# A change to a kernel

A Trainium2 kernel in Tile. Each change is traced through the code before it is run; then its result is given, and at the end why.

## The inputs

From the reference program:

~~~python
D_MODEL = 2048
BATCH = 1
SEQ = 256
DEPTH = 1
GRID_W = 64
CTX_LEN = 256
EPS = 1e-6
MLA_HEADS = 8
MLA_NOPE = 128
MLA_ROPE = 64
MLA_V = 128
MLA_Q_RANK = 512
MLA_KV_RANK = 512
MLA_SCALE = (MLA_NOPE + MLA_ROPE) ** -0.5
ROPE_BASE = 10000.0
NA_HEADS = 4
NA_HEAD_DIM = 128
NA_KH = 8
NA_KW = 16
NA_SCALE = NA_HEAD_DIM ** -0.5
FN_GROUPS = 4
FN_CH = 128
MLA_WIDTH = MLA_HEADS * MLA_V
NA_WIDTH = NA_HEADS * NA_HEAD_DIM
FN_WIDTH = FN_GROUPS * FN_CH
MIX_WIDTH = MLA_WIDTH + NA_WIDTH + FN_WIDTH
IN_SPLITS = (MLA_Q_RANK, MLA_KV_RANK, MLA_ROPE, NA_WIDTH, NA_WIDTH, NA_WIDTH, FN_WIDTH)
IN_COLS = sum(IN_SPLITS)
D_FF = 5632
CONV_W = 3
Q_BLOCK = 128
kernel_name = 'hybrid_mla_natten_fnet_convffn_prefix'
_drawn_inputs = setup_inputs
def setup_inputs(seed: int = 0) -> dict:
    key = jax.random.key(seed)
    ks = jax.random.split(key, 24)
    D = D_MODEL
    def nrm(k, shape, scale):
        return jax.random.normal(k, shape, jnp.float32) * scale
    return {
        'x': nrm(ks[0], (BATCH, SEQ, D), 1.0),
        'c': nrm(ks[1], (BATCH, D), 1.0),
        'ctx': nrm(ks[2], (BATCH, CTX_LEN, D), 1.0),
        'c_ctx': nrm(ks[3], (D,), 1.0),
        'w_mod': nrm(ks[4], (DEPTH, D, 6 * D), D ** -0.5),
        'b_mod': nrm(ks[5], (DEPTH, 6 * D), 0.02),
        'g_attn': 1.0 + nrm(ks[6], (DEPTH, D), 0.02),
        'g_ffn': 1.0 + nrm(ks[7], (DEPTH, D), 0.02),
        'w_in': nrm(ks[8], (DEPTH, D, IN_COLS), D ** -0.5),
        'g_q': 1.0 + nrm(ks[9], (DEPTH, MLA_Q_RANK), 0.02),
        'w_uq': nrm(ks[10], (DEPTH, MLA_Q_RANK, MLA_HEADS * (MLA_NOPE + MLA_ROPE)), MLA_Q_RANK ** -0.5),
        'g_kv': 1.0 + nrm(ks[11], (DEPTH, MLA_KV_RANK), 0.02),
        'w_ukv': nrm(ks[12], (DEPTH, MLA_KV_RANK, MLA_HEADS * (MLA_NOPE + MLA_V)), MLA_KV_RANK ** -0.5),
        'na_rpb': nrm(ks[13], (DEPTH, NA_HEADS, 2 * NA_KH - 1, 2 * NA_KW - 1), 0.1),
        'w_fnet': nrm(ks[14], (DEPTH, FN_GROUPS, FN_CH, FN_CH), FN_CH ** -0.5),
        'w_out': nrm(ks[15], (DEPTH, MIX_WIDTH, D), MIX_WIDTH ** -0.5),
        'w_up': nrm(ks[16], (DEPTH, D, 2 * D_FF), D ** -0.5),
        'conv_w': nrm(ks[17], (DEPTH, CONV_W, 2 * D_FF), CONV_W ** -0.5),
        'conv_b': nrm(ks[18], (DEPTH, 2 * D_FF), 0.02),
        'w_down': nrm(ks[19], (DEPTH, D_FF, D), D_FF ** -0.5),
        'g_final': 1.0 + nrm(ks[20], (D,), 0.02),
    }
def setup_inputs(seed=0):
    import zlib
    import numpy as np
    out = dict(_drawn_inputs(seed))
    spreads = {}
    factors = {'g_attn': 8.0,
     'g_ffn': 3.832,
     'g_q': 8.0,
     'g_kv': 8.0,
     'na_rpb': 8.0,
     'conv_b': 4.87,
     'g_final': 2.891}
    for name, (base, spread) in spreads.items():
        noise = np.random.default_rng([zlib.crc32(name.encode()), seed]).standard_normal(out[name].shape)
        drawn = base * np.exp(spread * noise) if base else spread * noise
        out[name] = __import__('jax').numpy.asarray(drawn.astype(out[name].dtype))
    for name, factor in factors.items():
        out[name] = (out[name] * factor).astype(out[name].dtype)
    return out
~~~

## The kernel

This version passes the check below. Parts that the changes do not touch are left out, as marked.

~~~python
from contextlib import ExitStack
import concourse.bass as bass
import concourse.tile as tile
from concourse import mybir
from concourse._compat import with_exitstack
F32 = mybir.dt.float32
F32R = mybir.dt.float32r
AF = mybir.ActivationFunctionType
ALU = mybir.AluOpType
AX = mybir.AxisListType
PSUM = bass.MemoryType.PSUM
P = 128
D = 2048
KT = 16
SEQ = 256
CTX = 256
EPS = 1e-6
MLA_SCALE = 192 ** -0.5
NA_SCALE = 128 ** -0.5
NEG = -1.0e30
N_FF = 44
DMA_AHEAD = 2
M2_LAG = 3
SUM_LAG = 6
CQ_AT = (3, 4, 5)
N_A, G1_CUT = 7, 2
UP_FIRST = 2
UP_PLAIN = 8
H_AT = 2
LOOK_A = 2
LOOK_O = 4
RATES = dict(A=0.17, V=0.45, B=0.2, NA=0.16, F=0.135, FN=0.464, MLA=0.292, O=0.226, UP=0.132, DN=0.428)
SWAP16 = [(i + 16) % 32 for i in range(32)]
def _columns(*parts):
    at, o = {}, 0
    for n, w in parts:
        at[n] = (o, o + w)
        o += w
    return at, o
SM, SM_W = _columns(("ident", 128), ("c1", 16), ("gq", 4), ("gkv", 4), ("gffn", 16), ("bsh2", 16), ("bsc2", 16),
                    ("conv", 352))
SA, SA_W = _columns(("c2", 32), ("bm1", 64), ("ga", 32))
@with_exitstack
def block_kernel(ctx: ExitStack, tc: tile.TileContext, a, out):
    nc = tc.nc
    act, dve, pe, pool, sync = nc.scalar, nc.vector, nc.tensor, nc.gpsimd, nc.sync
    const = ctx.enter_context(tc.tile_pool(name="const", bufs=1))
    sp = ctx.enter_context(tc.tile_pool(name="sp", bufs=1))
    pp = ctx.enter_context(tc.tile_pool(name="pp", bufs=1, space=PSUM))
    cnt = [0]
    def nm(s):
        cnt[0] += 1
        return f"{s}_{cnt[0]}"
    def b8(shape, dt=F32, s="b8"):
        return sp.tile(shape, dt, tag="b8", bufs=12, name=nm(s))
    def h8(shape, dt=F32, s="h8"):
        return sp.tile(shape, dt, tag="h8", bufs=4, name=nm(s))
    def b2(shape=(P, 512), dt=F32, s="b2"):
        return sp.tile(list(shape), dt, tag="b2", bufs=5, name=nm(s))
    def b1(shape=(P, 256), dt=F32, s="b1"):
        return sp.tile(list(shape), dt, tag="b1", bufs=4, name=nm(s))
    def tiny(w, s="ty"):
        return sp.tile([P, w], F32, tag=f"ty{8 if w <= 8 else 32}", bufs=16 if w <= 8 else 3, name=nm(s))
    def bank(s="ps"):
        return pp.tile([P, 512], F32, tag="ps", bufs=8, name=nm(s))
    sm = const.tile([P, SM_W], F32, name="sm")
    sa = sp.tile([P, SA_W], F32, tag="wm2", bufs=4, name="sa")
    act.dma_start(sa, a["small_a"])
    def smv(n):
        return sm[:, SM[n][0] : SM[n][1]] if n in SM else sa[:, SA[n][0] : SA[n][1]]
    ident = smv("ident")
    rope = const.tile([P, 2, SEQ], F32, name="rope")
    ones_r = const.tile([P, P], F32R, name="ones_r")
    dve.memset(ones_r.bitcast(F32), 1.0)
    ones = ones_r.bitcast(F32)
    mhalf = const.tile([P, 8], F32, name="mhalf")
    dve.memset(mhalf, -0.5)
    idt = const.tile([P, P], F32, name="idt")
    pool.affine_select(idt, ones, [[1, P]], ALU.is_equal, 0.0, base=0, channel_multiplier=-1)
    cs = sp.tile([P, KT, 32], F32, tag="acc", bufs=3, name="cs")
    dve.memset(cs, 0.0)
    act.activation(cs[:, :, 0:2], smv("c2").rearrange("p (k j) -> p k j", j=2), AF.Silu)
    c1 = const.tile([P, KT], F32, name="c1")
    def rstd(dst, ssq, n):
        w = ssq.shape[-1]
        v = tiny(w, "v")
        dve.tensor_scalar(v, ssq, 1.0 / n, EPS, ALU.mult, ALU.add)
        pool.tensor_tensor(dst, v, mhalf[:, :w], ALU.pow)
    def mm3(ps, lH, lL, rH, rL, first, last, skip=False):
        pe.matmul(ps, lH, rH, start=first, stop=False, skip_group_check=skip)
        pe.matmul(ps, lH, rL, start=False, stop=False, skip_group_check=skip)
        ins = pe.matmul(ps, lL, rH, start=False, stop=last, skip_group_check=skip).ins
        paced(3 * rH.shape[-1])
        return ins
    def paced(n):
        pace[1] += pace[0] * n * 0.427e-3
        if pace[1] >= 1:
            pace[1] -= 1
            fill()
    def split(H, L, src, scale=None):
        if scale is None:
            act.copy(H, src)
            return dve.tensor_tensor(L, src, H.bitcast(F32), ALU.subtract).ins
        else:
            act.activation(H, src, AF.Identity, bias=0.0, scale=scale)
            return dve.scalar_tensor_tensor(L, src, scale, H.bitcast(F32), ALU.mult, ALU.subtract).ins
    order = []
    for g in range(KT):
        order += [("m", g, 0), ("m", g, 1)] + [("A", g // 2)] * (1 - g % 2)
    order += [("V", i) for i in range(4)] + [("B", i) for i in range(2)]
    for j in range(6):
        order += [("B", 2 + j)] * (j < 4) + [("B", 6 + i) for i in range(3) if CQ_AT[i] == j]
    order += [("B", 9)] + [("F", i) for i in range(4)]
    order += [("uq", 0), ("uk", 0), ("uv", 0), ("uq", 1), ("uk", 1), ("uq", 2), ("uk", 2), ("uq", 3), ("uk", 3), ("uv", 1)]
    order += [("o", i) for i in range(16)]
    chunks = [(0, 16), (16, 12), (28, 8), (36, 8)]
    for lo, n in chunks:
        order += [("u", 2 * j + s) for j in range(lo, lo + n) for s in range(2)]
        order += [("d", (lo // 4 + q) * 4 + nb) for nb in range(4) for q in range(n // 4)]
    src = {"m": ("wm1", 2048), "A": ("wA", 1792), "V": ("wV", 2048), "B": ("wB", 2048), "F": ("wF", 2048),
           "uq": ("uq", 1536), "uk": ("uk", 1024), "uv": ("uv", 2048), "o": ("wo", 2048), "u": ("wup", 2048),
           "d": ("wdn", 2048)}
    raws, hls, late_half = {}, {}, []
    recent, last_split, last_dma = [None], [None], [None]
    pace = [0.0, 0.0]
    look = [4]
    ahead = [DMA_AHEAD]
    first_up = [("u", n) for n in range(2 * UP_FIRST)]
    quarters = []
    for key in order:
        if key == first_up[0]:
            quarters += [(k, i) for i in range(4) for k in first_up]
        elif key[0] != "m" and key not in first_up:
            quarters += [(key, i) for i in range(4)]
    lo, n = chunks[-1]
    kept = [("d", (lo // 4 + q) * 4 + 3) for q in range(n // 4 - 1)]
    st = [0, 0]
    def quarter(key):
        if key in kept:
            return b8([P, 2, 512], F32R, s="hk")
        return sp.tile([P, 2, 512], F32R, tag="hl", bufs=6, name=nm("hl"))
    def emit_dma(upto):
        while st[0] <= min(upto, len(order) - 1):
            key = order[st[0]]
            name, w = src[key[0]]
            idx = key[1] * 2 + key[2] if key[0] == "m" else key[1]
            raw = b8([P, 2048], s="raw")
            if key[0] == "A":
                sync.dma_start(raw[:, : w // 2], a[name][idx, :, : w // 2])
                late_half.append((raw[:, w // 2 : w], a[name][idx, :, w // 2 :]))
            else:
                last_dma[0] = sync.dma_start(raw[:, :w], a[name][idx]).ins
                if late_half and key[0] == "m" and key[2] == 1:
                    sync.dma_start(*late_half.pop())
            raws[key] = raw
            st[0] += 1
    def raw_tile(key, ahead):
        emit_dma(order.index(key) + ahead)
        return raws.pop(key)
    def take(key, i):
        n = quarters.index((key, i))
        while st[1] <= min(n + look[0], len(quarters) - 1):
            k, q = quarters[st[1]]
            if st[1] > n and order[order.index(k) - 1][0] == "m" and q == 0:
                break
            emit_dma(order.index(k) + ahead[0])
            o, hs = (896 * (q // 2) + 512 * (q % 2), 512 - 128 * (q % 2)) if k[0] == "A" else (
                q * src[k[0]][1] // 4, src[k[0]][1] // 4)
            t = quarter(k)
            with ExitStack() as held:
                if k == ("A", 0):
                    for made in x_made if q < 2 else (hx_made[-1], hmade[-1]):
                        held.enter_context(tc.issue_after(made))
                ins = split(t[:, 0, :hs], t[:, 1, :hs], raws[k][:, o : o + hs])
            hls[k, q] = recent[0] = t
            last_split[0] = ins
            if q == 3:
                raws.pop(k)
            st[1] += 1
        return hls.pop((key, i))
    def take4(key):
        return [take(key, i) for i in range(4)]
    b2v = const.tile([P, 2, KT], F32, name="b2v")
    gates = {}
    KIND = ("g", "sh", "sc", "g")
    M2 = [(blk, kt) for blk in (0, 1, 4, 5, 2, 3, 6, 7) for kt in range(KT)]
    m2 = {"dma": 0, "acc": 0, "t": {}, "due": None, "age": 0}
    def m2_dma(n):
        if m2["dma"] >= len(M2):
            return
        with ExitStack() as held:
            if m2["dma"] < 4 or m2["dma"] >= 96:
                hold = pool.tensor_copy(tiny(1, "hold"), recent[0][:, 1, 0:1].bitcast(F32)).ins
                held.enter_context(tc.issue_after(hold))
            for i in range(m2["dma"], min(m2["dma"] + n, len(M2))):
                blk, kt = M2[i]
                w = sp.tile([P, 1024], F32, tag="wm2", bufs=4, name=nm("wm2"))
                pool.dma_start(w, a["wm2"][blk * 16 + kt])
                m2["t"][i] = w
        m2["dma"] = min(m2["dma"] + n, len(M2))
    def m2_acc(flush=False):
        with tc.issue_after(last_split[0]):
            while m2["acc"] < m2["dma"] - (0 if flush else M2_LAG):
                i = m2["acc"]
                blk, kt = M2[i]
                w = m2["t"].pop(i)
                if kt == 0:
                    m2["a"] = sp.tile([P, 1024], F32, tag="acc", bufs=3, name=nm("acc"))
                    dve.tensor_scalar(m2["a"], w, c1[:, 0:1], None, ALU.mult)
                else:
                    dve.scalar_tensor_tensor(m2["a"], w, c1[:, kt : kt + 1], m2["a"], ALU.mult, ALU.add)
                m2["acc"] += 1
                if kt == KT - 1:
                    m2_end(blk, m2["a"])
    def m2_end(blk, acc):
        if KIND[blk // 2] != "g":
            m2["due"], m2["age"] = (blk, acc), SUM_LAG
            return
        H, L = [sp.tile([P, 1024], F32R, tag="acc", bufs=3, name=nm("acl")) for _ in range(2)]
        split(H, L, acc)
        m2["due"], m2["age"] = (blk, (H, L)), 0
    def m2_sum(now=False):
# ... lines 223 to 226 left out
        if KIND[blk // 2] != "g":
            ps = bank()
            for j in range(8):
                pe.matmul(ps[:, 2 * j : 2 * j + 2], v[:, j * P : (j + 1) * P], ones[:, 0:2], start=True, stop=True)
            o = "sh sc".split().index(KIND[blk // 2])
            dve.tensor_copy(b2v[:, o, 8 * (blk % 2) : 8 * (blk % 2) + 8],
                            ps[:, 0:16].rearrange("p (j o) -> p j o", o=2)[:, :, 0])
            return
        if blk % 2 == 0:
            gates[blk // 6] = b8([P, D], s="gate")
            sync.dma_start(gates[blk // 6], a["bgate"][blk // 6 : blk // 6 + 1, :].broadcast_to((P, D)))
        for h in range(2):
# ... lines 239 to 244 left out
    def fill():
        m2_sum()
        m2_acc(m2["dma"] == len(M2))
        m2_dma(1)
    def fill_to(n):
        while m2["acc"] < n:
            fill()
        m2_sum(True)
    xT = [b8([P, 4, 512], s="xT") for _ in range(4)]
    ssrx = const.tile([P, 16], F32, name="ssrx")
    ssx, sst, rx = ssrx[:, 0:8], ssrx[:, 8:12], ssrx[:, 12:16]
    xt = []
    for t in range(4):
        x_ = h8([P, D], s="x")
        for h in range(2):
            sync.dma_start(x_[:, h * 1024 : (h + 1) * 1024],
                           (a["x"] if t < 2 else a["ctx"])[(t % 2) * P : (t % 2 + 1) * P, h * 1024 : (h + 1) * 1024])
        xt.append(x_)
    emit_dma(order.index(("m", 1, 1)))
    hmade, hx_made, g1_last, m_mm, x_made = [], [], [], [], []
    def x_in():
        for t in range(4):
            for h in range(2):
                junk = sp.tile([P, 1024], F32, tag="acc", bufs=3, name=nm("junk"))
                last = act.activation(junk, xt[t][:, h * 1024 : (h + 1) * 1024], AF.Square,
                                      accum_out=ssx[:, 2 * t + h : 2 * t + h + 1]).ins
                for m in (2 * h, 2 * h + 1):
                    ps = bank()
                    for k in range(4):
                        kt = 4 * m + k
                        pe.transpose(ps[:, k * P : (k + 1) * P], xt[t][:, kt * P : (kt + 1) * P], idt)
                    copied = dve.tensor_copy(xT[m][:, :, t * P : (t + 1) * P], ps.rearrange("p (k q) -> p k q", k=4)).ins
        x_made.extend([last, copied])
        with tc.issue_after(last):
            act.dma_start(sm, a["small"])
    rxb = b2(s="rxb")
    def x_rms():
        sv = ssx.rearrange("p (t h) -> p t h", h=2)
        with tc.issue_after(x_made[1]):
            dve.tensor_tensor(sst, sv[:, :, 0], sv[:, :, 1], ALU.add)
        rstd(rx, sst, D)
        dgs = b2(s="dgx")
        r = dve.tensor_tensor(dgs.rearrange("p (t q) -> p t q", t=4),
                              idt.rearrange("p (o q) -> p o q", o=1).broadcast_to((P, 4, P)),
                              rx.rearrange("p (t o) -> p t o", o=1).broadcast_to((P, 4, P)), ALU.mult)
        x_made[1] = r.ins
        ps = bank()
        with tc.issue_after(m_mm[0]):
            x_made.append(pe.matmul(ps, ones, dgs, start=True, stop=True).ins)
        x_made[0] = act.copy(rxb, ps).ins
    hx, hc = [None] * 4, [None] * 4
    wt = {}
    bm1 = smv("bm1").rearrange("p (g s j) -> p g s j", g=KT, s=2)
    ga = smv("ga").rearrange("p (g j) -> p g j", g=KT)
    ms = bank("ms")
    def mod1_mm(g):
        with ExitStack() as held:
            if g:
                held.enter_context(tc.issue_after(g1_last[-1]))
            for q in range(2):
                w = raw_tile(("m", g, q), 6)
                w = w.rearrange("p (k n) -> p k n", k=8)
                for k in range(8):
                    r = 32 * (k % 4)
                    ins = pe.matmul(ms[r : r + 32, 0:256], cs[:, 8 * q + k, :], w[:, k, :], start=(q == 0 and k < 4),
                                    stop=(q == 1 and k >= 4), tile_position=(0, r)).ins
                m_mm.append(ins)
        sb = b1(s="part")
        act.copy(sb, ms[:, 0:256])
        return sb
    def mod1_h(kt, sb):
        with ExitStack() as held:
            for made in g1_last[-1:] if kt else x_made[1:]:
                held.enter_context(tc.issue_after(made))
            for s in range(2):
                pe.transpose(ms[:, 256 + s * P : 256 + (s + 1) * P], sb[:, s * P : (s + 1) * P], idt)
            t = tiny(4, "mt")
            tv = t.rearrange("p (s j) -> p s j", s=2)
            quarters_ = ms[:, 256:512].rearrange("p (s r c) -> p s c r", s=2, r=4)[:, :, 0:2, :]
            dve.tensor_reduce(tv, quarters_, AX.X, ALU.add)
        dve.tensor_tensor(tv, tv, bm1[:, kt], ALU.add)
        dve.scalar_tensor_tensor(tv[:, 1], tv[:, 1], 1.0, ga[:, kt], ALU.add, ALU.mult)
        m = kt // 4
        xk = xT[m][:, kt % 4, :]
        with ExitStack() as held:
            if kt:
                held.enter_context(tc.issue_after(hmade[-1]))
            dve.tensor_tensor(xk, xk, rxb, ALU.mult)
        if hx[m] is None:
            hx[m] = h8([P, 2, 4, SEQ], F32R, s="hx")
            hc[m] = b8([P, 2, 4, SEQ], F32R, s="hc")
        for j, hh in enumerate((hx, hc)):
            xs = xT[m][:, kt % 4, j * SEQ : (j + 1) * SEQ]
            A, B = tv[:, 1, j : j + 1], tv[:, 0, j : j + 1]
            H, L = hh[m][:, 0, kt % 4, :], hh[m][:, 1, kt % 4, :]
            h32 = b1(s="h32")
            hmade.append(dve.tensor_scalar(h32, xs, A, B, ALU.mult, ALU.add).ins)
            hx_made.append(act.activation(H, xs, AF.Identity, bias=B, scale=A).ins)
            dve.tensor_tensor(L, h32, H.bitcast(F32), ALU.subtract)
    def hsl(hh, kt, lo=0, n=SEQ):
        t = hh[kt // 4]
        return t[:, 0, kt % 4, lo : lo + n], t[:, 1, kt % 4, lo : lo + n]
    def g1(kt, tiles):
        for i in tiles:
            if i in (0, 4):
                wt["A"] = take(("A", kt // 2), 2 * (kt % 2) + i // 4)
            w, c0 = wt["A"], (i % 4) * P
            lH, lL = w[:, 0, c0 : c0 + P], w[:, 1, c0 : c0 + P]
            mm3(accs[i][:, :SEQ], lH, lL, *hsl(hx, kt), first=(kt == 0), last=(kt == KT - 1), skip=True)
            g1_last.append(mm3(accs[i][:, SEQ:], lH, lL, *hsl(hc, kt), first=False, last=(kt == KT - 1), skip=True))
    x_in()
    sb0 = mod1_mm(0)
    x_rms()
    accs = [bank(f"g1_{i}") for i in range(N_A)]
    for g in range(KT):
        if g == 0:
            mod1_h(0, sb0)
            continue
        if g == 1:
            g1(0, range(0, 4))
            with tc.issue_after(hx_made[-1]):
                act.dma_start(rope, a["rope"])
                act.activation(c1, smv("c1"), AF.Silu)
            pace[0] = RATES["A"]
        sb = mod1_mm(g)
        n = 5 if g == 1 else G1_CUT
        g1(g - 1, range(4 if g == 1 else 0, n))
        mod1_h(g, sb)
        g1(g - 1, range(n, N_A))
    g1(KT - 1, range(N_A))
    knH, knL = b8([P, 4, 512], F32R, s="knH"), b8([P, 4, 512], F32R, s="knL")
    ckv = b8([P, 4, 512], s="ckv")
    def ckv_evac(i, ps):
        act.copy(ckv[:, i, :], ps)
    for i in range(4):
        split(knH[:, i, :], knL[:, i, :], accs[i])
    for i in range(3):
        ckv_evac(i, accs[4 + i])
    def proj_T(key, ps, both, part=None):
        for kt in range(*((0, KT), (0, KT // 2), (KT // 2, KT))[0 if part is None else part + 1]):
            k = kt % 4
            if k == 0:
                t = take(key, kt // 4)
            lH, lL = t[:, 0, k * P : (k + 1) * P], t[:, 1, k * P : (k + 1) * P]
            mm3(ps[:, :SEQ], lH, lL, *hsl(hx, kt), first=(kt == 0), last=(kt == KT - 1), skip=True)
            if both:
                mm3(ps[:, SEQ:], lH, lL, *hsl(hc, kt), first=False, last=(kt == KT - 1), skip=True)
    def proj_N(kind, toks):
        pss = [bank() for _ in toks]
        for q in range(4):
            for k in range(4):
                kt = 4 * q + k
                t = take((kind, q), k)
                rH, rL = t[:, 0, :], t[:, 1, :]
                for ps, (hh, tt) in zip(pss, toks):
                    lH, lL = hsl(hh, kt, tt * P, P)
                    mm3(ps, lH, lL, rH, rL, kt == 0, kt == KT - 1)
        return pss
    pace[0] = RATES["V"]
    vnH, vnL = b8([P, 4, 512], F32R, s="vnH"), b8([P, 4, 512], F32R, s="vnL")
    for i, ps in enumerate(proj_N("V", [(hx, 0), (hx, 1), (hc, 0), (hc, 1)])):
        split(vnH[:, i, :], vnL[:, i, :], ps)
    pace[0] = RATES["B"]
    ps = bank()
    proj_T(("B", 0), ps, True)
    ckv_evac(3, ps)
    krH = const.tile([P, 512], F32R, name="krH")
    krL = const.tile([P, 512], F32R, name="krL")
    halves = [slice(0, 64), slice(64, 128)]
    def rope_T(ps, limbs):
        sw, r = b1(s="sw"), b1(s="rr")
        dve.stream_shuffle(sw, ps, SWAP16)
        dve.tensor_tensor(r, ps, rope[:, 0, :], ALU.mult)
        dve.tensor_tensor(sw, sw, rope[:, 1, :], ALU.mult)
        dve.tensor_tensor(r, r, sw, ALU.add)
        limbs(r)
    def qr_limbs(q):
        def limbs(src):
            for i, hs in enumerate(halves):
                act.copy(q[hs, i, 2, :], src[hs])
            for i, hs in enumerate(halves):
                dve.tensor_tensor(q[halves[1 - i], i, 2, :], src[hs], q[hs, i, 2, :].bitcast(F32), ALU.subtract)
        return limbs
    ps = bank()
    proj_T(("B", 1), ps, True)
    rope_T(ps[:, :SEQ], lambda r: split(krH[:, :SEQ], krL[:, :SEQ], r))
    split(krH[:, SEQ:], krL[:, SEQ:], ps[:, SEQ:])
    def kv_rms():
        ssk = b2(s="ssk")
# ... lines 434 to 438 left out
        ps = bank()
# ... lines 440 to 448 left out
    def kv_norm(dgs):
        ps = bank()
        pe.matmul(ps, ones, dgs, start=True, stop=True)
        kvH, kvL = b8([P, 4, 512], F32R, s="kvH"), b8([P, 4, 512], F32R, s="kvL")
        gkv = smv("gkv")
        for i in range(4):
            dve.scalar_tensor_tensor(ckv[:, i, :], ckv[:, i, :], gkv[:, i : i + 1], ps, ALU.mult, ALU.mult)
            split(kvH[:, i, :], kvL[:, i, :], ckv[:, i, :])
        return kvH, kvL
    mix = [None] * 4
    def mixt(m):
        if mix[m] is None:
            mix[m] = b8([P, 2, 4, SEQ], F32R, s="mix")
        return mix[m]
    def softmax(S, e, scale_ap=None):
        mx, total, inv = tiny(1, "mx"), tiny(1, "sm"), tiny(1, "rs")
        dve.tensor_reduce(mx, S, AX.X, ALU.max)
        if scale_ap is None:
            dve.tensor_scalar(mx, mx, -1.0, None, ALU.mult)
        else:
            dve.tensor_scalar(mx, mx, scale_ap, -1.0, ALU.mult, ALU.mult)
        act.activation(e, S, AF.Exp, bias=mx, scale=1.0 if scale_ap is None else scale_ap, accum_out=total)
        dve.reciprocal(inv, total)
        act.activation(e, e, AF.Copy, bias=0.0, scale=inv)
        return e
    def pt_stage(e, PT, qt):
        ps = bank()
        for k in range(4):
            pe.transpose(ps[:, k * P : (k + 1) * P], e[:, k * P : (k + 1) * P], ident)
        pv = ps.rearrange("p (k q) -> p k q", k=4)
        split(PT[:, 0, :, qt * P : (qt + 1) * P], PT[:, 1, :, qt * P : (qt + 1) * P], pv)
    def pv_stage(PT, vH, vL, head, m, j):
        ps = bank()
        for k in range(4):
            mm3(ps[:, :SEQ], vH[:, k, head * P : (head + 1) * P], vL[:, k, head * P : (head + 1) * P], PT[:, 0, k, :],
                PT[:, 1, k, :], k == 0, k == 3)
        split(mixt(m)[:, 0, j, :], mixt(m)[:, 1, j, :], ps[:, :SEQ])
    cq = b8([P, 2, 4, SEQ], F32R, s="cq")
    ssq = const.tile([P, SEQ], F32, name="ssq")
    gq = smv("gq")
    def cq_unit(i, part):
        if part == 0:
            wt["cq"] = bank()
        ps = wt["cq"]
# ... lines 493 to 495 left out
        if i == 0:
            act.activation(ssq, ps[:, :SEQ], AF.Square)
        else:
            sq = b1(s="sqq")
            act.activation(sq, ps[:, :SEQ], AF.Square)
            dve.tensor_tensor(ssq, ssq, sq, ALU.add)
        split(cq[:, 0, i, :], cq[:, 1, i, :], ps[:, :SEQ], gq[:, i : i + 1])
    def na_scores(h):
        es = []
        T = b2((P, 2, SEQ), s="T")
        for qt, r in [(qt, r) for qt in range(2) for r in range(2)]:
            lo = (3 - (2 * qt + r)) * 64
            with tc.issue_after(last_dma[0]):
                sync.dma_start(T[r * 64 : (r + 1) * 64, qt, :], a["T"][:, h, lo : lo + 256])
        for qt in range(2):
            ps = bank()
            mm3(ps, qn[:, 0, h, qt * P : (qt + 1) * P], qn[:, 1, h, qt * P : (qt + 1) * P], knH[:, h, :], knL[:, h, :],
                True, True)
            s = b2(s="S")
            dve.scalar_tensor_tensor(s[:, :SEQ], ps[:, :SEQ], NA_SCALE, T[:, qt, :], ALU.mult, ALU.add)
            act.activation(s[:, SEQ:], ps[:, SEQ:], AF.Copy, bias=0.0, scale=NA_SCALE)
            es.append(softmax(s, s))
        return es
    pace[0] = RATES["NA"]
    qn = b8([P, 2, 4, SEQ], F32R, s="qn")
    es, PTs = {}, {}
    for j in range(6):
# ... lines 523 to 533 left out
        if 1 <= j < 5:
            PT = PTs[j - 1] = b8([P, 2, 4, SEQ], F32R, s="PT")
# ... lines 536 to 542 left out
    def fn_prep():
        t = b8([P, 1792], s="dft")
        act.dma_start(t, a["dft"])
        fn["cs"], fn["w"] = b8([P, 2, 1024], F32R, s="cs"), b8([P, 2, 768], F32R, s="cw")
        split(fn["w"][:, 0, :], fn["w"][:, 1, :], t[:, 1024:])
        split(fn["cs"][:, 0, :], fn["cs"][:, 1, :], t[:, :1024])
    def fn_m():
        w = fn["w"]
        M = fn["M"] = h8([P, 2, 2, 512], F32R, s="M")
        for i in range(2):
            ps = bank()
            c0 = i * 128
            mm3(ps, w[:, 0, c0 : c0 + 128], w[:, 1, c0 : c0 + 128], w[:, 0, 256:], w[:, 1, 256:], True, True)
            split(M[:, 0, i, :], M[:, 1, i, :], ps)
    def fn_dft(g):
        cs_ = fn["cs"]
        ps = bank()
        for t in range(2):
            mm3(ps, f[:, 0, t, g * P : (g + 1) * P], f[:, 1, t, g * P : (g + 1) * P], cs_[:, 0, t * 512 : (t + 1) * 512],
                cs_[:, 1, t * 512 : (t + 1) * 512], t == 0, t == 1)
        AB = fn[g] = b8([P, 2, 512], F32R, s="AB")
        split(AB[:, 0, :], AB[:, 1, :], ps)
    def fn_out(g):
        M, AB = fn["M"], fn[g]
        ps = bank()
        for i in range(2):
            mm3(ps[:, :SEQ], M[:, 0, i, g * P : (g + 1) * P], M[:, 1, i, g * P : (g + 1) * P],
                AB[:, 0, i * SEQ : (i + 1) * SEQ], AB[:, 1, i * SEQ : (i + 1) * SEQ], i == 0, i == 1)
        split(mixt(3)[:, 0, g, :], mixt(3)[:, 1, g, :], ps[:, :SEQ])
# ... lines 572 to 575 left out
    for i, ps in enumerate(proj_N("F", [(hx, 0), (hx, 1)])):
        split(f[:, 0, i, :], f[:, 1, i, :], ps)
    rq = const.tile([P, 2], F32, name="rq")
    ps = bank()
# ... lines 580 to 586 left out
    def v_proj(hh, ts):
        if 0 in ts:
            wt[hh] = take4(("uv", hh))
            vt[hh] = b8([P, 4, 512], F32R, s="vH"), b8([P, 4, 512], F32R, s="vL")
        hl, (vH, vL) = wt[hh], vt[hh]
        for t in ts:
            ps = bank()
            for k in range(4):
                mm3(ps, kvH[:, k, t * P : (t + 1) * P], kvL[:, k, t * P : (t + 1) * P], hl[k][:, 0, :], hl[k][:, 1, :],
                    k == 0, k == 3)
            split(vH[:, t, :], vL[:, t, :], ps)
    def q_proj(p):
        hl = take4(("uq", p))
        q = qh[p] = h8([P, 2, 3, SEQ], F32R, s="qh")
        for i in (2, 0, 1):
            ps = bank()
            for k in range(4):
                w, c0 = hl[k], i * 128
                mm3(ps[:, :SEQ], w[:, 0, c0 : c0 + 128], w[:, 1, c0 : c0 + 128], cq[:, 0, k, :], cq[:, 1, k, :],
                    k == 0, k == 3)
            if i < 2:
                split(q[:, 0, i, :], q[:, 1, i, :], ps[:, :SEQ])
            else:
                rope_T(ps[:, :SEQ], qr_limbs(q))
    def k_proj(p, i):
        if i == 0:
            wt["k"] = take4(("uk", p))
            kh[p] = h8([P, 2, 2, 512], F32R, s="kh")
        hl = wt["k"]
        ps = bank()
        for k in range(4):
            w, c0 = hl[k], i * 128
            mm3(ps, w[:, 0, c0 : c0 + 128], w[:, 1, c0 : c0 + 128], kvH[:, k, :], kvL[:, k, :], k == 0, k == 3)
        split(kh[p][:, 0, i, :], kh[p][:, 1, i, :], ps)
    def mla_scores(h):
        p, i = h // 2, h % 2
        q, kk = qh[p], kh[p]
        es = []
        for qt in range(2):
            ps = bank()
            qs = slice(qt * P, (qt + 1) * P)
            mm3(ps, q[:, 0, i, qs], q[:, 1, i, qs], kk[:, 0, i, :], kk[:, 1, i, :], True, False)
            pe.matmul(ps, q[:, i, 2, qs], krH, start=False, stop=False)
            pe.matmul(ps, q[:, i, 2, qs], krL, start=False, stop=True)
            es.append(softmax(ps, b2(s="e"), rq[:, qt : qt + 1]))
        return es
    wo_ps = {}
    def wo_unit(nb, q, ks=range(4), t_outer=False):
        if q == 0:
            wo_ps[nb] = [bank() for _ in range(2)]
        m = mix[(2, 3, 0, 1)[q]]
        ws = {}
        for k, t in [(k, t) for t in range(2) for k in ks] if t_outer else [(k, t) for k in ks for t in range(2)]:
            if k not in ws:
                ws[k] = take(("o", nb * 4 + q), k)
            mm3(wo_ps[nb][t], m[:, 0, k, t * P : (t + 1) * P], m[:, 1, k, t * P : (t + 1) * P], ws[k][:, 0, :], ws[k][:, 1, :],
                q == 0 and k == 0, q == 3 and k == 3)
    pace[0] = RATES["FN"]
    look[0] = LOOK_A
    fn_m()
    q_proj(0)
# ... lines 648 to 672 left out
    for h in range(8):
        for d in dense[h][0]:
            d()
        nxt = mla_scores(h + 1) if h < 7 else None
        PT = b8([P, 2, 4, SEQ], F32R, s="PT")
        for qt in range(2):
# ... lines 679 to 683 left out
    pace[0] = RATES["O"]
    look[0] = LOOK_O
    x2 = [b8([P, D], s="x2") for _ in range(2)]
    for t in range(2):
        sync.dma_start(x2[t], a["x"][t * P : (t + 1) * P, :])
    ss2 = const.tile([P, 2, 4], F32, name="ss2")
    A2 = const.tile([P, KT], F32, name="A2")
    B2 = const.tile([P, KT], F32, name="B2")
    h2 = [h8([P, 2, 4, SEQ + 8], F32R, s="h2") for _ in range(4)]
    def x2_cols(nb, t, gate, ss=None):
        cols = slice(nb * 512, nb * 512 + 512)
        tm = sp.tile([P, 512], F32, tag="acc", bufs=3, name=nm("tm"))
        dve.tensor_tensor(tm, wo_ps[nb][t], gate[:, cols], ALU.mult)
        dve.tensor_tensor(x2[t][:, cols], x2[t][:, cols], tm, ALU.add)
        if ss is not None:
            act.activation(tm, x2[t][:, cols], AF.Square, accum_out=ss[:, t, nb : nb + 1])
    def h_cols(nb):
        for i in range(2):
            ps = bank()
            for k in range(2):
                kt = 4 * nb + 2 * i + k
                for t in range(2):
                    pe.transpose(ps[:, k * SEQ + t * P : k * SEQ + (t + 1) * P], x2[t][:, kt * P : (kt + 1) * P], ident)
            for k in range(2):
                kt = 4 * nb + 2 * i + k
                h = h2[nb]
                split(h[:, 0, kt % 4, :SEQ], h[:, 1, kt % 4, :SEQ], ps[:, k * SEQ : (k + 1) * SEQ], A2[:, kt : kt + 1])
    for nb in range(4):
        for q in range(4):
            if nb or q == 3:
                wo_unit(nb, q, t_outer=(nb == 3 and q == 3))
        if nb == 0:
            fill_to(32)
        for t in range(2):
            x2_cols(nb, t, gates[0], ss2)
        if nb == H_AT:
            fill_to(64)
            dve.tensor_tensor(A2, b2v[:, 1, :], smv("bsc2"), ALU.add)
            dve.scalar_tensor_tensor(A2, A2, 1.0, smv("gffn"), ALU.add, ALU.mult)
        for n in range(nb + 1) if nb == H_AT else [nb] if nb > H_AT else []:
            h_cols(n)
    fill_to(96)
    dve.tensor_tensor(B2, b2v[:, 0, :], smv("bsh2"), ALU.add)
    for m in range(4):
        for j in range(2):
            b = B2[:, 4 * m : 4 * m + 4].rearrange("p (k o) -> p k o", o=1)
            split(h2[m][:, 0, :, SEQ + j : SEQ + j + 1], h2[m][:, 1, :, SEQ + j : SEQ + j + 1], b)
    s2, r2 = tiny(2, "s2"), tiny(2, "r2")
    dve.tensor_reduce(s2, ss2, AX.X, ALU.add)
    rstd(r2, s2, D)
    rb = sp.tile([P, SEQ], F32, tag="rb", bufs=1, name="rb")
    def rb_make():
        ps = bank()
        for t in range(2):
            dg = b1((P, P), s="dg")
            dve.tensor_scalar(dg, ident, r2[:, t : t + 1], None, ALU.mult)
            pe.matmul(ps[:, t * P : (t + 1) * P], ones, dg, start=True, stop=True)
        dve.tensor_copy(rb, ps[:, :SEQ])
    conv = smv("conv").rearrange("p (j f) -> p j f", f=4)
    ss3 = const.tile([P, 2, 4], F32, name="ss3")
    def up_mm(n):
        pss = [bank() for _ in n]
        for q in range(4):
            for i, ps in zip(n, pss):
                w = take(("u", i), q)
                for k in range(4):
                    kt = 4 * q + k
                    mm3(ps[:, : SEQ + 2], w[:, 0, k * P : (k + 1) * P], w[:, 1, k * P : (k + 1) * P],
                        *hsl(h2, kt, 0, SEQ + 2), kt == 0, kt == KT - 1)
            if q == 0 and len(n) > 2:
                rb_make()
        return pss
    hn = []
    def hn_make(m):
        t = sp.tile([P, 4, SEQ], F32, tag="acc", bufs=3, name=nm("hf"))
        dve.tensor_tensor(t, h2[m][:, 0, :, :SEQ].bitcast(F32), h2[m][:, 1, :, :SEQ].bitcast(F32), ALU.add)
        dve.tensor_tensor(t, t, rb.rearrange("p (o n) -> p o n", o=1).broadcast_to((P, 4, SEQ)), ALU.mult)
        hn.append(b8([P, 4, 2, SEQ], F32R, s="hn"))
        for k in range(4):
            b = B2[:, 4 * m + k : 4 * m + k + 1]
            H, L = hn[m][:, k, 0, :], hn[m][:, k, 1, :]
            act.activation(H, t[:, k, :], AF.Identity, bias=b, scale=1.0)
            dve.scalar_tensor_tensor(L, t[:, k, :], b, H.bitcast(F32), ALU.add, ALU.subtract)
    def up_mm2(i):
        ps = bank()
        for q in range(4):
            w = take(("u", i), q)
            for k in range(4):
                kt = 4 * q + k
                h = hn[q]
                pe.matmul(ps, w[:, 0, k * P : (k + 1) * P], h[:, k].rearrange("p s n -> p (s n)"), start=kt == 0, stop=False, skip_group_check=True)
                pe.matmul(ps[:, :SEQ], w[:, 1, k * P : (k + 1) * P], h[:, k, 0, :], start=False, stop=kt == KT - 1,
                          skip_group_check=True)
                paced(3 * SEQ)
        return ps
    def up_act(j, pss, plain):
        cv = []
        for s in range(2):
            ps = pss[s]
            c = conv[:, 2 * j + s, :]
            if plain:
# ... lines 785 to 787 left out
                act.activation(ps[:, :SEQ], ps[:, :SEQ], AF.Identity, bias=ub, scale=1.0)
            else:
                lo = b1(s="lo")
                act.copy(lo, ps[:, SEQ:])
                dve.tensor_tensor(ps[:, :SEQ], ps[:, :SEQ], lo, ALU.add)
            t = b2((P, SEQ), s="cv")
            act.activation(t, ps[:, :SEQ], AF.Identity, bias=c[:, 3:4], scale=c[:, 1:2])
            dve.scalar_tensor_tensor(t[:, 1:], ps[:, : SEQ - 1], c[:, 0:1], t[:, 1:], ALU.mult, ALU.add)
            dve.scalar_tensor_tensor(t[:, : SEQ - 1], ps[:, 1:SEQ], c[:, 2:3], t[:, : SEQ - 1], ALU.mult, ALU.add)
            cv.append(t)
        act.activation(cv[0], cv[0], AF.Silu)
        dve.tensor_tensor(cv[0], cv[0], cv[1], ALU.mult)
        return cv[0]
    def finish(t):
        s3, r3 = tiny(1, "s3"), tiny(1, "r3")
        dve.tensor_reduce(s3, ss3[:, t, :], AX.X, ALU.add)
        rstd(r3, s3, D)
        x, o = x2[t], out[t * P : (t + 1) * P, :]
        act.activation(x[:, 1024:1536], x[:, 1024:1536], AF.Copy, bias=0.0, scale=r3)
        act.dma_start(o[:, 1024:1536], x[:, 1024:1536])
        dve.tensor_scalar(x[:, :1024], x[:, :1024], r3, None, ALU.mult)
        sync.dma_start(o[:, :1024], x[:, :1024])
        dve.scalar_tensor_tensor(x[:, 1536:], x[:, 1536:], r3, gfin[:, 1536:], ALU.mult, ALU.mult)
        sync.dma_start(o[:, 1536:], x[:, 1536:])
    pace[0] = RATES["UP"]
    ahead[0] = 3
    for ci, (lo, n) in enumerate(chunks):
        last = ci == len(chunks) - 1
        at = []
        pend = []
        def store():
            i, v = pend.pop(0)
            if i % 4 == 0:
                at.append((b8 if ci == 0 and i < UP_PLAIN else h8)([P, 2, 4, SEQ], F32R, s="act"))
            split(at[i // 4][:, 0, i % 4, :], at[i // 4][:, 1, i % 4, :], v)
        j = lo
        while j < lo + n:
            g = UP_FIRST if j == 0 else 1
            pss = []
            plain = j < UP_PLAIN
            if ci == 0:
                pace[0] = RATES["UP"] * (0.5 if plain else 1)
            if g > 1:
                pss = up_mm(range(2 * j, 2 * j + 2 * g))
            elif plain:
                pss = up_mm([2 * j]) + up_mm([2 * j + 1])
            else:
                pss = [up_mm2(2 * j), up_mm2(2 * j + 1)]
            for i in range(g):
                v = up_act(j + i, pss[2 * i : 2 * i + 2], plain)
                if plain and (j + i) % 2:
                    hn_make((j + i) // 2)
                if pend:
                    store()
                pend.append((j + i - lo, v))
            j += g
        store()
# ... lines 845 to 847 left out
        if last:
            gfin = b8([P, D], s="gfin")
            sync.dma_start(gfin, a["gfin"][0:1, :].broadcast_to((P, D)))
        for nb in range(4):
            if ci == 0 and nb == 2:
                fill_to(128)
                pace[0] = 0
            wo_ps[nb] = [bank() for _ in range(2)]
            ws = {}
            qk = [(q, k) for q in range(n // 4) for k in range(4)]
            for q, k, t in ([(q, k, t) for t in range(2) for q, k in qk] if last and nb == 3 else
                            [(q, k, t) for q, k in qk for t in range(2)]):
                if (q, k) not in ws:
                    ws[q, k] = take(("d", (lo // 4 + q) * 4 + nb), k)
                w = ws[q, k]
                mm3(wo_ps[nb][t], at[q][:, 0, k, t * P : (t + 1) * P], at[q][:, 1, k, t * P : (t + 1) * P],
                    w[:, 0, :], w[:, 1, :], q == 0 and k == 0, q == n // 4 - 1 and k == 3)
            for t in range(2):
                x2_cols(nb, t, gates[1], ss3 if last else None)
                if last and nb < 3:
                    cols = slice(nb * 512, nb * 512 + 512)
                    dve.tensor_tensor(x2[t][:, cols], x2[t][:, cols], gfin[:, cols], ALU.mult)
                elif last:
                    finish(t)
def _layout(i):
# ... lines 873 to 875 left out
    def vec(v):
        return v.reshape(-1, P).T
    def tiles_k(w, k):
        K, N = w.shape
        return cont(w.reshape(K // (k * P), k, P, N).transpose(0, 2, 1, 3)).reshape(K // (k * P), P, k * N)
    def tiles_n(w):
        K, N = w.shape
        return cont(w.reshape(K // P, P, N // P, P).transpose(2, 1, 0, 3)).reshape(N // P, P, K)
    d = {}
    d["x"], d["ctx"] = cont(i["x"][0]), cont(i["ctx"][0])
    wm = i["w_mod"][0]
    sh = wm[:, :2048].reshape(2, 8, P, KT, 1, P)
    sc = wm[:, 2048:4096].reshape(2, 8, P, KT, 1, P)
    d["wm1"] = cont(cat([sh, sc], axis=4).transpose(3, 0, 2, 1, 4, 5)).reshape(32, P, 2048)
    d["wm2"] = cont(wm[:, 4096:].reshape(KT, P, 8, 1024).transpose(2, 0, 1, 3)).reshape(128, P, 1024)
    bm = i["b_mod"][0]
    d["bgate"] = cat([bm[4096:6144].reshape(1, 2048), bm[10240:].reshape(1, 2048)], axis=0)
# ... lines 893 to 914 left out
    st = np.clip(wi - 8, 0, 48)
# ... lines 916 to 933 left out
    CS = np.concatenate([np.cos(t256), np.sin(t256)], axis=1).reshape(2, P, 512).transpose(1, 0, 2).reshape(P, 1024)
    k = 1.0 / np.sqrt(256.0 * 128.0)
    CS = np.concatenate([CS, np.cos(t128) * k, -np.sin(t128) * k], axis=1).astype(f32)
    d["dft"] = cat([CS, cont(i["w_fnet"][0].transpose(1, 0, 2)).reshape(P, 512)], axis=1)
    c, cc = i["c"][0], i["c_ctx"]
    def two(v):
        return cat([v[..., None], v[..., None]], axis=-1)
# ... lines 941 to 946 left out
        np.eye(P, dtype=f32), vec(c), vec(i["g_q"][0]), vec(i["g_kv"][0]), vec(i["g_ffn"][0]), vec(bm[6144:8192]), vec(bm[8192:10240]), cv], axis=1)
    return d
def kernel(**inputs):
# ... lines 950 to 956 left out
    for name, v in laid.items():
        v = np.ascontiguousarray(v)
        arrays[f"in_{name}_dram"] = v
        aps[name] = nc.dram_tensor(f"in_{name}_dram", v.shape, F32, kind="ExternalInput").ap()
    out = nc.dram_tensor("out_0_dram", (SEQ, D), F32, kind="ExternalOutput").ap()
# ... lines 962 to 966 left out
~~~

## The check

Each version is built for the chip and then run in the instruction-level simulator with its race detector on. The run must end, and the outputs must be finite and agree with the reference within bounds. A version can fail by a data race, a semaphore race, a deadlock, NaN or inf, wrong values, a read of memory that it has not written, or a refusal by the build. The simulator fills memory that was never written with NaN and refuses most reads of bytes that still belong to an earlier tile. Tile gives a tile its slot at its first write; tiles of one tag take their slots in the order in which the code first writes them, while other ready work may be reordered; a deadlock over slots is found when the kernel is built.

## Change 1, to the kernel above

~~~diff
--- before.py
+++ after.py
@@ -28,7 +28,7 @@
 UP_PLAIN = 8
 H_AT = 2
 LOOK_A = 2
-LOOK_O = 4
+LOOK_O = 3
 RATES = dict(A=0.17, V=0.45, B=0.2, NA=0.16, F=0.135, FN=0.464, MLA=0.292, O=0.226, UP=0.132, DN=0.428)
 SWAP16 = [(i + 16) % 32 for i in range(32)]
 def _columns(*parts):
@@ -123,22 +123,22 @@
     raws, hls, late_half = {}, {}, []
     recent, last_split, last_dma = [None], [None], [None]
     pace = [0.0, 0.0]
-    look = [4]
+    look = [0]
     ahead = [DMA_AHEAD]
     first_up = [("u", n) for n in range(2 * UP_FIRST)]
-    quarters = []
+    half_tiles = []
     for key in order:
         if key == first_up[0]:
-            quarters += [(k, i) for i in range(4) for k in first_up]
+            half_tiles += [(k, i) for i in range(2) for k in first_up]
         elif key[0] != "m" and key not in first_up:
-            quarters += [(key, i) for i in range(4)]
+            half_tiles += [(key, i) for i in range(2)]
     lo, n = chunks[-1]
     kept = [("d", (lo // 4 + q) * 4 + 3) for q in range(n // 4 - 1)]
     st = [0, 0]
-    def quarter(key):
+    def limb_tile(key):
         if key in kept:
-            return b8([P, 2, 512], F32R, s="hk")
-        return sp.tile([P, 2, 512], F32R, tag="hl", bufs=6, name=nm("hl"))
+            return b8([P, 2, 1024], F32R, s="hk")
+        return sp.tile([P, 2, 1024], F32R, tag="hl", bufs=3, name=nm("hl"))
     def emit_dma(upto):
         while st[0] <= min(upto, len(order) - 1):
             key = order[st[0]]
@@ -157,27 +157,29 @@
     def raw_tile(key, ahead):
         emit_dma(order.index(key) + ahead)
         return raws.pop(key)
+    def raw_half(k, h):
+        w = src[k[0]][1] // 2
+        return raws[k][:, h * w : (h + 1) * w]
     def take(key, i):
-        n = quarters.index((key, i))
-        while st[1] <= min(n + look[0], len(quarters) - 1):
-            k, q = quarters[st[1]]
-            if st[1] > n and order[order.index(k) - 1][0] == "m" and q == 0:
-                break
+        n = 2 * half_tiles.index((key, i // 2)) + i % 2
+        while 2 * st[1] <= n + look[0] and st[1] < len(half_tiles):
+            k, h = half_tiles[st[1]]
             emit_dma(order.index(k) + ahead[0])
-            o, hs = (896 * (q // 2) + 512 * (q % 2), 512 - 128 * (q % 2)) if k[0] == "A" else (
-                q * src[k[0]][1] // 4, src[k[0]][1] // 4)
-            t = quarter(k)
+            v = raw_half(k, h)
+            t = limb_tile(k)
+            w = v.shape[-1]
             with ExitStack() as held:
                 if k == ("A", 0):
-                    for made in x_made if q < 2 else (hx_made[-1], hmade[-1]):
+                    for made in x_made if h < 1 else (hx_made[-1], hmade[-1]):
                         held.enter_context(tc.issue_after(made))
-                ins = split(t[:, 0, :hs], t[:, 1, :hs], raws[k][:, o : o + hs])
-            hls[k, q] = recent[0] = t
-            last_split[0] = ins
-            if q == 3:
+                last_split[0] = split(t[:, 0, :w], t[:, 1, :w], v)
+            hls[k, h] = recent[0] = t
+            if h == 1:
                 raws.pop(k)
             st[1] += 1
-        return hls.pop((key, i))
+        t = hls[key, i // 2] if i % 2 == 0 else hls.pop((key, i // 2))
+        w = src[key[0]][1] // 4 if key[0] != "A" else 512
+        return t[:, :, (i % 2) * w : src[key[0]][1] // 2 if i % 2 else w]
     def take4(key):
         return [take(key, i) for i in range(4)]
     b2v = const.tile([P, 2, KT], F32, name="b2v")
@@ -261,7 +263,7 @@
                            (a["x"] if t < 2 else a["ctx"])[(t % 2) * P : (t % 2 + 1) * P, h * 1024 : (h + 1) * 1024])
         xt.append(x_)
     emit_dma(order.index(("m", 1, 1)))
-    hmade, hx_made, g1_last, m_mm, x_made = [], [], [], [], []
+    hmade, hx_made, g1_last, m_mm, x_made, parts = [], [], [], [], [], []
     def x_in():
         for t in range(4):
             for h in range(2):
@@ -310,7 +312,7 @@
                                     stop=(q == 1 and k >= 4), tile_position=(0, r)).ins
                 m_mm.append(ins)
         sb = b1(s="part")
-        act.copy(sb, ms[:, 0:256])
+        parts.append(act.copy(sb, ms[:, 0:256]).ins)
         return sb
     def mod1_h(kt, sb):
         with ExitStack() as held:
@@ -352,6 +354,22 @@
             lH, lL = w[:, 0, c0 : c0 + P], w[:, 1, c0 : c0 + P]
             mm3(accs[i][:, :SEQ], lH, lL, *hsl(hx, kt), first=(kt == 0), last=(kt == KT - 1), skip=True)
             g1_last.append(mm3(accs[i][:, SEQ:], lH, lL, *hsl(hc, kt), first=False, last=(kt == KT - 1), skip=True))
+    def a_limbs(kt, made):
+        k, h = ("A", kt // 2), kt % 2
+        emit_dma(order.index(k))
+        v, t = raw_half(k, h), limb_tile(k)
+        assert half_tiles[st[1]] == (k, h)
+        with tc.issue_after(made):
+            act.copy(t[:, 0, :896], v)
+        def low():
+            with tc.issue_after(hmade[-1]):
+                last_split[0] = dve.tensor_tensor(t[:, 1, :896], v, t[:, 0, :896].bitcast(F32), ALU.subtract).ins
+            recent[0] = t
+        hls[k, h] = t
+        if h == 1:
+            raws.pop(k)
+        st[1] += 1
+        return low
     x_in()
     sb0 = mod1_mm(0)
     x_rms()
@@ -367,10 +385,13 @@
                 act.activation(c1, smv("c1"), AF.Silu)
             pace[0] = RATES["A"]
         sb = mod1_mm(g)
+        low = a_limbs(g, parts[-1])
         n = 5 if g == 1 else G1_CUT
         g1(g - 1, range(4 if g == 1 else 0, n))
         mod1_h(g, sb)
+        low()
         g1(g - 1, range(n, N_A))
+    look[0] = LOOK_O
     g1(KT - 1, range(N_A))
     knH, knL = b8([P, 4, 512], F32R, s="knH"), b8([P, 4, 512], F32R, s="knL")
     ckv = b8([P, 4, 512], s="ckv")
@@ -743,14 +764,15 @@
     ss3 = const.tile([P, 2, 4], F32, name="ss3")
     def up_mm(n):
         pss = [bank() for _ in n]
-        for q in range(4):
+        for half in range(2):
             for i, ps in zip(n, pss):
-                w = take(("u", i), q)
-                for k in range(4):
-                    kt = 4 * q + k
-                    mm3(ps[:, : SEQ + 2], w[:, 0, k * P : (k + 1) * P], w[:, 1, k * P : (k + 1) * P],
-                        *hsl(h2, kt, 0, SEQ + 2), kt == 0, kt == KT - 1)
-            if q == 0 and len(n) > 2:
+                for q in (2 * half, 2 * half + 1):
+                    w = take(("u", i), q)
+                    for k in range(4):
+                        kt = 4 * q + k
+                        mm3(ps[:, : SEQ + 2], w[:, 0, k * P : (k + 1) * P], w[:, 1, k * P : (k + 1) * P],
+                            *hsl(h2, kt, 0, SEQ + 2), kt == 0, kt == KT - 1)
+            if half == 0 and len(n) > 2:
                 rb_make()
         return pss
     hn = []
~~~

### Trace

1. The hunks.
- `LOOK_O` 4 → 3.
- `look` starts at 0; `quarters` becomes `half_tiles`; tag "hl" goes from 6 × [P,2,512] to 3 × [P,2,1024]; "hk" in "b8" becomes [P,2,1024].
- `raw_half`, new `take`: splits a half of a raw tile, returns a quarter view; the `break` is removed.
- `parts` records the `act.copy` of `sb`.
- `a_limbs` splits the "A" halves in two stages, high limb on ScalarE, low limb later on VectorE.
- The g loop calls `a_limbs` and `low()`; `look[0] = LOOK_O` after it.
- `up_mm` loops over half, weight, quarter.

2. Space. "hl": 6 × 4096 = 24576 bytes per partition before, 3 × 8192 = 24576 after. "hk": 2 × 1024 × 4 = 8192, the size of `raw = b8([P, 2048])`. Last chunk (36, 8): `kept` = [("d", 39)]. It took four "b8" slots and now takes two. No growth.

3. Views returned by `take`. The slice reads `(i%2)*w : (src//2 if i%2 else w)`.
- "A": half width 896; i even 0:512, i odd 512:896. Old offsets were 896·(q//2) + 512·(q%2) with widths 512 and 384, the same columns. `g1` reads c0 up to 384+128 for tiles 0..3 and up to 256+128 = 384 for tiles 4..6. Inside the 896 written columns.
- "uq": half 768, w = 384, views 0:384 and 384:768; `q_proj` reads `i * 128` up to 384.
- "uk": half 512, w = 256; `k_proj` reads up to 256.
- 2048-wide keys: 0:512 and 512:1024.
For the keys other than "A", quarter i is raw columns i·w onward as before, and all views start on fp32 elements in SBUF.

4. Look-ahead. The condition is `2 * st[1] <= n + look[0]`, n = 2·idx + i%2.
- look 3, i even: st ≤ idx+1, two tiles live.
- look 3, i odd: 2·st ≤ 2·idx+4, st ≤ idx+2, three tiles: the current half and two ahead.
- look 2: st ≤ idx+1 for both parities.
The tile idx+2 needs the slot of idx−1. That is safe where every reader of idx−1 is issued before this `take`, or at least depends on nothing behind the split on ScalarE or VectorE. Each user is tested below.

5. "A" phase, look 0. `g1(0, range(0, 4))` takes (A0, 0): n = 0, tile 0 is split under `x_made`, st = 1. g = 1: `a_limbs(1)` has k = (A,0), h = 1, matching `half_tiles[1]`; st = 2, `raws.pop` after `v` is captured. `g1(0, range(4, 5))` takes (A0, 1): n = 1, 4 ≤ 1 false, pop of `hls[A0, 0]`. g = 2: `a_limbs(2)` is (A1, 0) = index 2; `g1(1, ...)` takes i = 2, n = 2, then i = 3, n = 3; no split inside. g = 15: (A7, 1) = index 15, st = 16. The assert holds on each trip, and the branch `(hx_made[-1], hmade[-1])` is never reached.

6. Is a low limb read before `low()` writes it? As weights, tile g is read only by `g1(g, ...)`, traced after `low()` of trip g. `m2_dma` reads `recent[0][:, 1, 0:1]`; `recent[0] = t` is set inside `low()` after the write, so between the two stages it still names tile g−1, fully written. Column 0 of the low limb lies in `:896`. The suspicion ends at that assignment.

7. Do the new order edges form a cycle? The high copy follows `parts[-1]`, both on ScalarE. It needs the slot of tile g−3, read by `g1(g-3)`, issued before `mod1_mm(g)`. It also needs the raw half: h = 1 uses the `late_half` DMA. For (A0, 1): `emit_dma(order.index(("m", 1, 1)))` traces it before the loop. Order runs m(2j,0), m(2j,1), A j, m(2j+1,0), m(2j+1,1), so the late half of A j is issued after m(2j+1,1), which `mod1_mm(2j+1)` has emitted before `a_limbs(2j+1)`. A7: m(15,1) closes it. `low()` follows `hmade[-1]` on VectorE and waits on the ScalarE copy, which does not wait on anything from `mod1_h(g)`. `m2_acc` follows `last_split[0]`, an instruction already traced. Every edge points backward in trace order.

8. Removed `break`. It stopped look-ahead into an "A" tile or V0 whose predecessor is "m". With look 0 nothing runs ahead. At `g1(15)`, look 3: take (A7, 2), n = 30, st ≤ 16 makes V0 half 0; take (A7, 3), n = 31, st ≤ 17. Live: 15, 16, 17; 17 replaces 14, whose readers are in `g1(14)`. All "m" tiles are emitted by then.

9. `proj_N`, `proj_T`, `up_mm2`: quarters are consumed in sequence. At an odd take of idx, the readers of idx−1 are all issued. "V", "B", "F" run at look 3 with three tiles. `cq_unit` and the NA loop are partly left out; `proj_T` with `part` splits at kt = 8, a half boundary.

10. `take4`, look 2 (`look[0] = LOOK_A` precedes `q_proj(0)`). On entry from "F" at look 3, take (F3, 1) has made uq0 half 0 and the last take (F3, 3) uq0 half 1. `take4(uq0)`: i = 2 makes st ≤ idx(h1)+1, uk0 half 0, in the slot of F3's last half. Three live: both halves and one ahead. Next `take4(uk0)`: i = 0 makes uk0 h1 in the slot of uq0 h0; i = 2 makes uv0 h0 in the slot of uq0 h1. Before, i = 3 with look 2 made two quarters ahead, six slots, and `take4` traced four new quarters needing all four old slots before its matmuls. The requirement on deferred readers (`k_proj(p, 1)`, `v_proj`) is thus identical: all of the previous weight free. The call order is in lines left out.

11. `wo_unit`. Early units run at look 2; from `look[0] = LOOK_O` at 3. The risky case is `t_outer` for ("o", 15): t = 0 takes k = 0..3, t = 1 rereads both halves. With h0 = idx: k = 1 makes idx+1, idx+2; k = 2, n = 2·idx+2, st ≤ idx+2; k = 3, n = 2·idx+3, 2·st ≤ 2·idx+6, st ≤ idx+3. Tile idx+3 (u1 half 0) needs the slot of idx, whose t = 1 matmuls are traced later. Do those matmuls wait on anything behind that split? They read `mix` and tiles idx, idx+1, all written, and write `wo_ps[3][1]`, whose bank is held since q = 0. A `fill()` in between could trace `m2_sum` matmuls needing VectorE work. Before, k = 3 with look 4 made eight quarters against six slots, q6 and q7 waiting on q0 and q1 in the same way; slots are given at first write and other ready work may be reordered, so the split simply waits for the t = 1 reads of k = 0, 1.

12. `up_mm(range(0, 4))`. `half_tiles` order: (u0..u3, 0), then (u0..u3, 1); the loop takes half, i, q in that order, each tile finished before the next. Per `ps`, kt runs 0..7 then 8..15, start at kt = 0, stop at 15, one bank each. `rb_make` still runs once, before `up_act`. Single calls `up_mm([2j])` run q = 0..3.

13. Down projection, last chunk, nb = 3, t outer: d39 sits in two "b8" tiles; d43 halves are the last entries, `st[1] < len(half_tiles)` stops there. Two "hl" tiles held over t = 1, plus d42's last half, already read.

14. Weighing. Values, matmul shapes and space are unchanged; all accesses are tracked tile accesses. The remaining risks are a slot deadlock at build, at ("o", 15) or in "b8" where raws are released at different times. The riskiest new access is the delayed low limb, closed by `recent[0] = t` inside `low()` and by `low()` preceding `g1(g, ...)`. The forecast is a pass.

Verdict before the run: it passes the check (chance of passing: 77 in 100).

### Result

The version passed the check.

## Why change 1 passed

A near version read memory that it had not written, or went out of bounds:

~~~text
RuntimeError: Attempt to read data for sbuf tensor hl_88_562 (id: 78) accessed memory that's potentially conflicting with
  - hl_64_333 (line 141, id: 54)
~~~

From that version to this one:

~~~diff
--- before.py
+++ after.py
@@ -365,5 +365,6 @@
             with tc.issue_after(hmade[-1]):
                 last_split[0] = dve.tensor_tensor(t[:, 1, :896], v, t[:, 0, :896].bitcast(F32), ALU.subtract).ins
-        hls[k, h] = recent[0] = t
+            recent[0] = t
+        hls[k, h] = t
         if h == 1:
             raws.pop(k)
~~~

The weakest place is the gap between the two stages of `a_limbs`: the high limb is copied at once, the low limb only in `low()`. Between them `g1(g - 1, ...)` runs `mm3`, `paced`, `fill`, `m2_dma`, whose `hold` copy reads `recent[0][:, 1, 0:1]` while `m2["dma"] < 4`. The rule comes from the check and the message: most reads of bytes that still belong to an earlier tile are refused. `recent[0] = t` inside `low()`, after the subtract, keeps `recent[0]` on tile g−1, already written.

The near version set `recent[0] = t` before `low()`. By hand (not run): each `mm3` adds 0.17 × 768 × 0.427e-3 = 0.05575, so the first four fills fall on `mm3` 18, 36, 54 and 72. Counted once `pace[0]` is set, trips 1 to 3 trace 6, 14 and 14, so trip 4 traces 35 to 38 before `low()`, and only fill 36 lands in a gap. It reads the unwritten low limb of tile 4, whose slot (one of three) last held tile 1: counting the calls of `nm` gives tile 1 the name hl_64 and tile 4 the name hl_88, the two in the message. The message does not name the reader.

In the kernel before the change the same `hold` line was safe because `split` wrote both limbs before `recent[0] = t`. The chip is not run.

The trace in hindsight. Step 6 decided it: it found the `hold` read and closed it at `recent[0] = t` inside `low()`. It did not count `pace` to show that a fill really lands in the gap (trip 4).

Step 11 has one false statement: "k = 1 makes idx+1, idx+2". Tile idx+1 was already split at the take of ("o", 14), quarter 3; k = 1 makes only idx+2. The conclusion is unaffected.

Steps 9 and 10 rested on left-out lines (`cq_unit`, the NA loop, the order of `k_proj` and `v_proj`). Step 11 rested on reordering and on likeness to the old code. The pass settles the slot-deadlock doubts of step 14, at ("o", 15) and in "b8".

To carry over. When one fill of a tile is split into two stages with other code traced between, list every name that points at the tile (here `recent[0]` and `hls[k, h]` among them) and check that each reader through that name, ordering-only copies included, is traced after the stage that writes its bytes.
